# Compressed-attention stage: a fourth score buffer, and the wait for its stored probabilities moved into the attention stage

A Trainium2 kernel in raw Bass, reviewed for correctness before it was run.

## The reference

~~~python
import jax, jax.numpy as jnp
from jax import lax
import numpy as np
D_MODEL = 1024
BATCH = 1
SEQ = 1024
DEPTH = 2
N_MIXERS = 2
NSA_HEADS = 16
NSA_KV_GROUPS = 4
NSA_HEAD_DIM = D_MODEL // NSA_HEADS
NSA_HPG = NSA_HEADS // NSA_KV_GROUPS
NSA_KV_W = NSA_KV_GROUPS * NSA_HEAD_DIM
N_BRANCH = 3
CMP_LEN = 32
CMP_STRIDE = 16
CMP_HIDDEN = NSA_HEAD_DIM
SLC_LEN = 64
SLC_TOPN = 8
WINDOW = 512
Q_BLOCK = 128
FORCE_SCORE = 1.0e4
NEG_BIG = -1.0e30
NSA_SPLITS = [NSA_HEADS * NSA_HEAD_DIM + k * NSA_KV_W for k in range(0, 7)]
NSA_IN_W = NSA_HEADS * NSA_HEAD_DIM + 6 * NSA_KV_W + N_BRANCH * NSA_HEADS
SG_WIDTH = 2 * D_MODEL
SG_GROUPS = 16
SG_GROUP_W = SG_WIDTH // SG_GROUPS
SG_CHUNK = 128
FFN_HIDDEN = 2816
CONV_W = 3
EPS = 1e-6
N_NSA_LAYERS = (DEPTH + 1) // 2
N_SG_LAYERS = DEPTH // 2
kernel_name = "nsa_gmlp_interleaved_convffn_trunk"
def rmsnorm(x, g):
    xf = x.astype(jnp.float32)
    y = xf * lax.rsqrt(jnp.mean(xf * xf, axis=-1, keepdims=True) + EPS)
    return (y * g.astype(jnp.float32)).astype(x.dtype)
def layernorm(x, g, b):
    xf = x.astype(jnp.float32)
    mu = jnp.mean(xf, axis=-1, keepdims=True)
    var = jnp.mean(jnp.square(xf - mu), axis=-1, keepdims=True)
    y = (xf - mu) * lax.rsqrt(var + EPS)
    return (y * g.astype(jnp.float32) + b.astype(jnp.float32)).astype(x.dtype)
def masked_softmax(s, mask):
    s = jnp.where(mask, s.astype(jnp.float32), NEG_BIG)
    m = jnp.max(s, axis=-1, keepdims=True)
    e = jnp.where(mask, jnp.exp(s - m), 0.0)
    den = jnp.sum(e, axis=-1, keepdims=True)
    return e / jnp.maximum(den, 1e-30)
def compress_blocks(k, pe, w1, w2):
    T = k.shape[1]
    n_cmp = (T - CMP_LEN) // CMP_STRIDE + 1
    idx = np.arange(n_cmp)[:, None] * CMP_STRIDE + np.arange(CMP_LEN)[None, :]
    kb = k[:, idx] + pe[None, None, :, None, :]
    kb = jnp.transpose(kb, (0, 1, 3, 2, 4)).reshape(k.shape[0], n_cmp, NSA_KV_GROUPS, CMP_LEN * NSA_HEAD_DIM)
    h = jax.nn.gelu(jnp.einsum('bngf,fh->bngh', kb, w1))
    return jnp.einsum('bngh,hd->bngd', h, w2)
def cmp_to_slc_weights(n_cmp, n_slc):
    cs = np.arange(n_cmp)[:, None] * CMP_STRIDE
    ss = np.arange(n_slc)[None, :] * SLC_LEN
    ov = np.clip(np.minimum(cs + CMP_LEN, ss + SLC_LEN) - np.maximum(cs, ss), 0, None)
    return jnp.asarray(ov.astype(np.float32) / np.float32(CMP_LEN))
def nsa_mixer(x, w_in, cmp_pe, cmp_w1, cmp_w2, w_out):
    B, T, _ = x.shape
    G, HPG, DH = NSA_KV_GROUPS, NSA_HPG, NSA_HEAD_DIM
    scale = DH ** -0.5
    proj = x @ w_in
    q, kc, vc, ks, vs, kw, vw, gl = jnp.split(proj, NSA_SPLITS, axis=-1)
    q = q.reshape(B, T, G, HPG, DH)
    kc, vc, ks, vs, kw, vw = [a.reshape(B, T, G, DH) for a in (kc, vc, ks, vs, kw, vw)]
    gates = jax.nn.sigmoid(gl.astype(jnp.float32)).reshape(B, T, G, HPG, N_BRANCH)
    t = jnp.arange(T)
    kcmp = compress_blocks(kc, cmp_pe[0], cmp_w1[0], cmp_w2[0])
    vcmp = compress_blocks(vc, cmp_pe[1], cmp_w1[1], cmp_w2[1])
    n_cmp = kcmp.shape[1]
    cmp_end = jnp.arange(n_cmp) * CMP_STRIDE + CMP_LEN - 1
    cmp_mask = cmp_end[None, :] <= t[:, None]
    s_cmp = jnp.einsum('btghd,bngd->bghtn', q, kcmp) * scale
    p_cmp = masked_softmax(s_cmp, cmp_mask)
    o_cmp = jnp.einsum('bghtn,bngd->btghd', p_cmp.astype(vcmp.dtype), vcmp)
    n_slc = T // SLC_LEN
    imp = jnp.einsum('bghtn,nj->bgtj', p_cmp, cmp_to_slc_weights(n_cmp, n_slc))
    j = jnp.arange(n_slc)[None, :]
    blk = (t // SLC_LEN)[:, None]
    valid = j <= blk
    forced = (j == 0) | (j == blk) | (j == blk - 1)
    score = jnp.where(valid, imp + jnp.where(forced, FORCE_SCORE, 0.0), -FORCE_SCORE)
    n_sel = min(SLC_TOPN, n_slc)
    _, sel = lax.top_k(score, n_sel)
    ks_blocks = jnp.transpose(ks.reshape(B, n_slc, SLC_LEN, G, DH), (0, 3, 1, 2, 4))
    vs_blocks = jnp.transpose(vs.reshape(B, n_slc, SLC_LEN, G, DH), (0, 3, 1, 2, 4))
    kw_pad = jnp.pad(kw, ((0, 0), (WINDOW, 0), (0, 0), (0, 0)))
    vw_pad = jnp.pad(vw, ((0, 0), (WINDOW, 0), (0, 0), (0, 0)))
    gather = jax.vmap(jax.vmap(lambda blocks, ix: blocks[ix]))
    def block_fn(qb):
        s0 = qb * Q_BLOCK
        tq = s0 + jnp.arange(Q_BLOCK)
        qblk = lax.dynamic_slice_in_dim(q, s0, Q_BLOCK, axis=1)
        sel_b = lax.dynamic_slice_in_dim(sel, s0, Q_BLOCK, axis=2)
        kg = gather(ks_blocks, sel_b).reshape(B, G, Q_BLOCK, n_sel * SLC_LEN, DH)
        vg = gather(vs_blocks, sel_b).reshape(B, G, Q_BLOCK, n_sel * SLC_LEN, DH)
        kpos = (sel_b[..., None] * SLC_LEN + jnp.arange(SLC_LEN)).reshape(B, G, Q_BLOCK, n_sel * SLC_LEN)
        smask = (kpos <= tq[None, None, :, None])[:, :, None]
        s_s = jnp.einsum('bqghd,bgqkd->bghqk', qblk, kg) * scale
        p_s = masked_softmax(s_s, smask).astype(vg.dtype)
        o_s = jnp.einsum('bghqk,bgqkd->bqghd', p_s, vg)
        kwin = lax.dynamic_slice_in_dim(kw_pad, s0, WINDOW + Q_BLOCK, axis=1)
        vwin = lax.dynamic_slice_in_dim(vw_pad, s0, WINDOW + Q_BLOCK, axis=1)
        wpos = s0 - WINDOW + jnp.arange(WINDOW + Q_BLOCK)
        wmask = (wpos[None, :] <= tq[:, None]) & (wpos[None, :] > tq[:, None] - WINDOW) & (wpos[None, :] >= 0)
        s_w = jnp.einsum('bqghd,bkgd->bghqk', qblk, kwin) * scale
        p_w = masked_softmax(s_w, wmask).astype(vwin.dtype)
        o_w = jnp.einsum('bghqk,bkgd->bqghd', p_w, vwin)
        return o_s, o_w
    o_slc, o_win = lax.map(block_fn, jnp.arange(T // Q_BLOCK))
    o_slc = jnp.moveaxis(o_slc, 0, 1).reshape(B, T, G, HPG, DH)
    o_win = jnp.moveaxis(o_win, 0, 1).reshape(B, T, G, HPG, DH)
    o = (gates[..., 0:1] * o_cmp + gates[..., 1:2] * o_slc + gates[..., 2:3] * o_win).astype(x.dtype)
    return o.reshape(B, T, NSA_HEADS * DH) @ w_out
def sg_mixer(x, w_in, ln_g, ln_b, w_sp, b_sp, w_out):
    B, T, _ = x.shape
    z = jax.nn.gelu(x @ w_in)
    u, v = jnp.split(z, 2, axis=-1)
    v = layernorm(v, ln_g, ln_b)
    nc = T // SG_CHUNK
    v = v.reshape(B, nc, SG_CHUNK, SG_GROUPS, SG_GROUP_W)
    causal = jnp.tril(jnp.ones((SG_CHUNK, SG_CHUNK), dtype=bool))
    w = jnp.where(causal[None], w_sp, 0.0).astype(v.dtype)
    mixed = jnp.einsum('gts,bnsgf->bntgf', w, v) + b_sp.T[None, None, :, :, None]
    return (u * mixed.reshape(B, T, SG_WIDTH)) @ w_out
def conv_ffn(x, w_up, conv_w, conv_b, w_down):
    h = x @ w_up
    C = h.shape[-1]
    h = lax.conv_general_dilated(
        h, conv_w.reshape(CONV_W, 1, C).astype(h.dtype), window_strides=(1,),
        padding=[(CONV_W - 1, 0)], dimension_numbers=('NWC', 'WIO', 'NWC'),
        feature_group_count=C) + conv_b
    g, val = jnp.split(h, 2, axis=-1)
    return (jax.nn.silu(g) * val) @ w_down
def setup_inputs(seed: int = 0) -> dict:
    key = jax.random.key(seed)
    ks = jax.random.split(key, 18)
    nrm = jax.random.normal
    f32 = jnp.float32
    D, E, F, DH = D_MODEL, SG_WIDTH, FFN_HIDDEN, NSA_HEAD_DIM
    return {
        "x": nrm(ks[0], (BATCH, SEQ, D), f32),
        "norm_gains": 1.0 + 0.02 * nrm(ks[1], (DEPTH, 4, D), f32),
        "nsa_w_in": nrm(ks[2], (N_NSA_LAYERS, D, NSA_IN_W), f32) * D ** -0.5,
        "nsa_cmp_pe": 0.1 * nrm(ks[3], (N_NSA_LAYERS, 2, CMP_LEN, DH), f32),
        "nsa_cmp_w1": nrm(ks[4], (N_NSA_LAYERS, 2, CMP_LEN * DH, CMP_HIDDEN), f32) * (CMP_LEN * DH) ** -0.5,
        "nsa_cmp_w2": nrm(ks[5], (N_NSA_LAYERS, 2, CMP_HIDDEN, DH), f32) * CMP_HIDDEN ** -0.5,
        "nsa_w_out": nrm(ks[6], (N_NSA_LAYERS, NSA_HEADS * DH, D), f32) * (NSA_HEADS * DH) ** -0.5,
        "sg_w_in": nrm(ks[7], (N_SG_LAYERS, D, 2 * E), f32) * D ** -0.5,
        "sg_ln_g": 1.0 + 0.02 * nrm(ks[8], (N_SG_LAYERS, E), f32),
        "sg_ln_b": 0.02 * nrm(ks[9], (N_SG_LAYERS, E), f32),
        "sg_w_sp": nrm(ks[10], (N_SG_LAYERS, SG_GROUPS, SG_CHUNK, SG_CHUNK), f32) * SG_CHUNK ** -0.5,
        "sg_b_sp": 1.0 + 0.02 * nrm(ks[11], (N_SG_LAYERS, SG_GROUPS, SG_CHUNK), f32),
        "sg_w_out": nrm(ks[12], (N_SG_LAYERS, E, D), f32) * E ** -0.5,
        "ffn_w_up": nrm(ks[13], (DEPTH, D, 2 * F), f32) * D ** -0.5,
        "ffn_conv_w": nrm(ks[14], (DEPTH, CONV_W, 2 * F), f32) * CONV_W ** -0.5,
        "ffn_conv_b": 0.02 * nrm(ks[15], (DEPTH, 2 * F), f32),
        "ffn_w_down": nrm(ks[16], (DEPTH, F, D), f32) * F ** -0.5,
    }
def reference(x, norm_gains, nsa_w_in, nsa_cmp_pe, nsa_cmp_w1, nsa_cmp_w2, nsa_w_out,
              sg_w_in, sg_ln_g, sg_ln_b, sg_w_sp, sg_b_sp, sg_w_out,
              ffn_w_up, ffn_conv_w, ffn_conv_b, ffn_w_down):
    for i in range(DEPTH):
        g = norm_gains[i]
        slot = i // N_MIXERS
        h = rmsnorm(x, g[0])
        if i % N_MIXERS == 0:
            m = nsa_mixer(h, nsa_w_in[slot], nsa_cmp_pe[slot], nsa_cmp_w1[slot],
                          nsa_cmp_w2[slot], nsa_w_out[slot])
        else:
            m = sg_mixer(h, sg_w_in[slot], sg_ln_g[slot], sg_ln_b[slot],
                         sg_w_sp[slot], sg_b_sp[slot], sg_w_out[slot])
        x = x + rmsnorm(m, g[1])
        h = rmsnorm(x, g[2])
        x = x + rmsnorm(conv_ffn(h, ffn_w_up[i], ffn_conv_w[i], ffn_conv_b[i], ffn_w_down[i]), g[3])
    return x
_drawn_inputs = setup_inputs
def setup_inputs(seed=0):
    import zlib
    import numpy as np
    out = dict(_drawn_inputs(seed))
    spreads = {}
    factors = {}
    for name, (base, spread) in spreads.items():
        noise = np.random.default_rng([zlib.crc32(name.encode()), seed]).standard_normal(out[name].shape)
        drawn = base * np.exp(spread * noise) if base else spread * noise
        out[name] = __import__('jax').numpy.asarray(drawn.astype(out[name].dtype))
    for name, factor in factors.items():
        out[name] = (out[name] * factor).astype(out[name].dtype)
    return out
~~~

## The kernel before

This version passed the check below.

Parts that the change does not touch are left out, as marked.

~~~python
from contextlib import ExitStack
import concourse.bass as bass
from concourse import mybir
ALU = mybir.AluOpType
ACT = mybir.ActivationFunctionType
AX = mybir.AxisListType
F32 = mybir.dt.float32
F32R = mybir.dt.float32r
BF16 = mybir.dt.bfloat16
P = 128
D = 1024
T = 1024
NT = T // P
KD = D // P
HALF = 512
EPS = 1e-6
HEADS, GROUPS, DH = 16, 4, 64
HPG = HEADS // GROUPS
SCALE = DH ** -0.5
CMP_LEN, CMP_STRIDE = 32, 16
NCMP = (T - CMP_LEN) // CMP_STRIDE + 1
SLC_LEN, TOPN, WINDOW = 64, 8, 512
NSLC = T // SLC_LEN
FIRST_SEL = TOPN * SLC_LEN // P
FORCE, NEG = 1.0e4, -1.0e30
GATES = 3 * HEADS
KVW = GROUPS * DH
F = 2816
KF = F // P
E = 2 * D
KE = E // P
FM_TILES = (HEADS * DH + 4 * KVW) // P
BASE = 16640
CONST_AT, H_AT, Y_AT, WORK = 0, 4, 68, 100
class Chip:
    def __init__(self, nc, ctx):
        self.nc, self.tensors, self.in_stage = nc, {}, []
        self.banks = ctx.enter_context(nc.psum_tensor("banks", [P, 8, HALF], F32))
# ... lines 39 to 43 left out
        self.gates = self.at("gates", CONST_AT + 1.5, [P, NT, GATES])
        self.hT = [self.at(n, H_AT + 32 * j, [P, KD, T], F32R) for j, n in enumerate(("hT_hi", "hT_lo"))]
        self.y = self.at("y", Y_AT, [P, NT, D])
    def semaphore(self, name):
        self.in_stage.append(self.nc.alloc_semaphore(name=name))
        return self.in_stage[-1]
    def end_stage(self):
        self.nc.clear_and_free_semaphores(self.in_stage)
        self.nc.all_engine_barrier()
        self.in_stage = []
    def at(self, name, kb, shape, dt=F32):
        if name not in self.tensors:
            self.tensors[name] = self.nc.alloc_sbuf_tensor_at(name, shape, dt, offset=BASE + int(kb * 1024))
        return self.tensors[name]
def pair(ap):
# ... lines 59 to 72 left out
class Norm:
    PER_LOAD = 2
    def __init__(self, nc, chip, tag, x_in, x_out=None, post_gain=None, pre_gain=None, y_done=None,
                 x_at=WORK, rest_at=WORK + 32, lag=4, coming=(), coming_after=None):
        sem = lambda n: chip.semaphore(f"{tag}_{n}")
# ... lines 78 to 196 left out
def first_norm_stage(nc, chip, ctx, norm, w_fm):
    coming = [(raw[:], w_fm[c].rearrange("p (k c) -> p k c", k=KD)) for c, raw in enumerate(projection_raw(chip))]
    norm = Norm(nc, chip, coming=coming, **norm)
    filled, cut = (chip.semaphore(f"const_{n}") for n in ("filled", "cut"))
# ... lines 201 to 242 left out
def ffn_stage(nc, chip, ctx, tag, w_up, w_down, conv, norm):
    sem = lambda n: chip.semaphore(f"{tag}_{n}")
    ROUNDS = KF // 2
# ... lines 246 to 453 left out
def gmlp_v_stage(nc, chip, ctx, w_v, v_out, w_u, w_sp):
    sem = lambda n: chip.semaphore(f"v_{n}")
    CHUNKS, PIECES, KP = E // HALF, 4, 2
# ... lines 457 to 582 left out
def gmlp_stage(nc, chip, ctx, w_u, w_down, v_in, ln_g, ln_b, b_sp, norm):
    sem = lambda n: chip.semaphore(f"sg_{n}")
    ROUNDS = KE // 2
# ... lines 586 to 732 left out
                add_down(i, t)
        combine(1, KE - 1)
        dve.wait_ge(y_free, (ROUNDS - 1) * NT + 2)
        norm.vector(dve, before=lambda t: add_down(ROUNDS - 1, t))
    @block.tensor
    def _(pe):
        def gate(c, n):
            pe.wait_ge(up_w_ready, n + 1)
            pe.wait_ge(gelu_done, n)
            feature_major_product(nc, chip, 0, up_hi[c], up_lo[c]).then_inc(u_done, 1)
        def mix(c, n):
            pe.wait_ge(v_loaded[c], (n - c) * 8 + 16)
            pe.wait_ge(mix_biased, n)
            for s in range(NT):
                last = nc.tensor.matmul(banks[:, 2 + s // 4, (s % 4) * P:(s % 4 + 1) * P], vg[c][:, s, :],
                                        w_spT[:, bass.ds(n, 1), :].rearrange("s a t -> s (a t)"), start=True, stop=True)
            last.then_inc(mix_done, 1)
        def up(c, n):
            gate(c, n)
            mix(c, n)
        pe.sem_inc(u_done, 1)
        mix(0, 0)
        pe.wait_ge(rows_loaded, 32)
        pe.wait_ge(sums_kept, 1)
        for g in range(KE):
            last = nc.tensor.matmul(banks[:, 4 + g // 4, (g % 4) * P:(g % 4 + 1) * P], left[:, g * P:(g + 1) * P],
                                    right[:, g * P:(g + 1) * P], start=True, stop=True)
        last.then_inc(spread, 1)
        with pe.Fori(0, ROUNDS - 1) as i:
            up(1, i * 2 + 1)
            up(0, i * 2 + 2)
            down_product(nc, chip, pe, i, p_hi, p_lo, down_hi, down_lo, prod_split, down_w_ready, y_free, down_done)
        up(1, KE - 1)
        down_product(nc, chip, pe, ROUNDS - 1, p_hi, p_lo, down_hi, down_lo, prod_split, down_w_ready, y_free, down_done,
                     a_first=2)
        norm.tensor(pe)
FT_AT, KT_AT, V_AT, SEL_AT, ONEHOT_AT, VC_AT = 68, 116, 148, 164, 166, 174
SLC, WIN = 0, 1
class NsaState:
    def __init__(self, chip):
        self.qT = chip.at("qT", FT_AT, [P, HEADS // 2, T])
        self.cmp_in = chip.at("cmp_in", FT_AT + 32, [P, 2, GROUPS, T // 2])
        self.kT = chip.at("kT", KT_AT, [P, 2, GROUPS, T])
        self.v = chip.at("v_tok", V_AT, [P, NT, 2 * KVW])
        self.selT = chip.at("selT", SEL_AT, [GROUPS * NSLC, T], BF16)
        self.onehot = chip.at("onehot", ONEHOT_AT, [GROUPS * NSLC, GROUPS, T], BF16)
        self.vc = chip.at("vc_split", VC_AT, [NCMP, GROUPS, P], F32R)
def projection_raw(chip):
    return [chip.at(f"proj_raw_{c}", 164 + 4 * j, [P, KD, P]) for j, c in enumerate("ab")]
def nsa_projection_stage(nc, chip, ctx, nsa, w_fm, w_tok):
    sem = lambda n: chip.semaphore(f"proj_{n}")
    loaded, value_loaded = ([sem(f"{n}_{c}") for c in "ab"] for n in ("loaded", "value_loaded"))
    w_hi_done, w_ready, product_done, kept = sem("w_hi_done"), sem("w_ready"), sem("product_done"), sem("kept")
    value_w_hi, value_w_ready = sem("value_w_hi"), sem("value_w_ready")
    raw = projection_raw(chip)
    w_hi = [chip.at(f"proj_hi_{c}", 172 + 8 * j, [P, KD, P], F32R) for j, c in enumerate("ab")]
    w_lo = [chip.at(f"proj_lo_{c}", 176 + 8 * j, [P, KD, P], F32R) for j, c in enumerate("ab")]
    ROUNDS, Q_ROUNDS = FM_TILES // 2, HEADS // 4
    WIDTHS = [KVW, KVW + GATES]
    RAW_AT, HI_AT = (188, 164), (196, 176)
    value_raw = [chip.at(f"proj_value_raw{p}", RAW_AT[p], [P, KD, WIDTHS[p]]) for p in range(2)]
    value_lo = [chip.at(f"proj_value_lo{p}", RAW_AT[p], [P, KD, WIDTHS[p]], F32R) for p in range(2)]
    value_hi = [chip.at(f"proj_value_hi{p}", HI_AT[p], [P, KD, WIDTHS[p]], F32R) for p in range(2)]
    hT_hi, hT_lo = chip.hT
    bank_of = lambda t: (t + 4) % 8
    block = ctx.enter_context(nc.Block())
    @block.sync
    def _(sp):
        def load(c, n):
            sp.dma_start(raw[c][:], w_fm[n].rearrange("p (k c) -> p k c", k=KD)).then_inc(loaded[c], 16)
        def load_values(p):
            sp.dma_start(value_raw[p][:], w_tok[:, KD * KVW * p:KD * (KVW * p + WIDTHS[p])].rearrange(
                "p (k n) -> p k n", k=KD)).then_inc(value_loaded[p], 16)
        load_values(0)
        with sp.Fori(0, ROUNDS - 1) as i:
            for c in range(2):
                sp.wait_ge(w_ready, i * 2 + (c + 1))
                load(c, i * 2 + (c + 2))
        sp.wait_ge(w_ready, FM_TILES)
        sp.wait_ge(product_done, FM_TILES - 1)
        load_values(1)
    @block.scalar
    def _(act):
        def split(c, i, wait=None):
            if wait is not None:
                act.wait_ge(loaded[c], i * 16)
                act.wait_ge(product_done, wait)
            nc.scalar.activation(w_hi[c][:], raw[c][:], ACT.Copy).then_inc(w_hi_done, 1)
        def split_values(p):
            act.wait_ge(value_loaded[p], 16)
            nc.scalar.activation(value_hi[p][:], value_raw[p][:], ACT.Copy).then_inc(value_w_hi, 1)
        def keep(c, i):
            act.wait_ge(product_done, i * 2 + (c + 1))
            nc.scalar.activation(nsa.qT[:, bass.ds(i * 2 + c, 1), :].rearrange("p a t -> p (a t)"),
                                 pair(chip.banks[:, 2 * c:2 * c + 2, :]), ACT.Copy).then_inc(kept, 1)
        def keep_to_compress(c, i):
            act.wait_ge(product_done, i * 2 + (c + 1))
            for g in range(2):
                for parity in range(2):
                    last = nc.scalar.activation(nsa.cmp_in[64 * parity:64 * parity + 64, i - Q_ROUNDS, 2 * c + g, :],
                                                pair(chip.banks[64 * g:64 * g + 64, 2 * c:2 * c + 2, :])[:, parity::2], ACT.Copy)
            last.then_inc(kept, 1)
        def keep_keys(c, i):
            act.wait_ge(product_done, i * 2 + (c + 1))
            for g in range(2):
                for rows in range(2):
                    last = nc.scalar.activation(nsa.kT[64 * rows:64 * rows + 64, i - Q_ROUNDS - 2, 2 * c + g, :],
                                                pair(chip.banks[64 * g:64 * g + 64, 2 * c:2 * c + 2, :]), ACT.Copy)
            last.then_inc(kept, 1)
        def keep_values(p, t):
            act.wait_ge(product_done, FM_TILES + NT * p + t + 1)
            source = chip.banks[:, bank_of(t), 0:WIDTHS[p]]
            last = nc.scalar.activation(nsa.v[:, t, KVW * p:KVW * (p + 1)], source[:, 0:KVW], ACT.Copy)
            if p == 1:
                last = nc.scalar.activation(chip.gates[:, t, :], source[:, KVW:], ACT.Sigmoid)
# ... lines 848 to 857 left out
        for i in range(Q_ROUNDS, ROUNDS):
            for c in range(2):
                if i < Q_ROUNDS + 2:
                    keep_to_compress(c, i)
                else:
                    keep_keys(c, i)
                if i < ROUNDS - 1:
                    split(c, i + 1, wait=i * 2 + c + 1)
        split_values(1)
        for p in range(2):
            for t in range(NT):
                keep_values(p, t)
    @block.gpsimd
    def _(pool):
        with pool.Fori(0, ROUNDS) as i:
            for c in range(2):
                pool.wait_ge(w_hi_done, i * 2 + (c + 1))
                nc.gpsimd.tensor_tensor(w_lo[c][:], raw[c][:], w_hi[c][:].bitcast(F32), ALU.subtract).then_inc(w_ready, 1)
        for p in range(2):
            pool.wait_ge(value_w_hi, p + 1)
            nc.gpsimd.tensor_tensor(value_lo[p][:], value_raw[p][:], value_hi[p][:].bitcast(F32),
                                    ALU.subtract).then_inc(value_w_ready, 1)
    @block.tensor
    def _(pe):
        with pe.Fori(0, ROUNDS) as i:
            for c in range(2):
                pe.wait_ge(w_ready, i * 2 + (c + 1))
                pe.wait_ge(kept, i * 2 + (c + 1))
                feature_major_product(nc, chip, 2 * c, w_hi[c], w_lo[c]).then_inc(product_done, 1)
        for p in range(2):
            pe.wait_ge(value_w_ready, p + 1)
            for t in range(NT):
                if p or t >= 4:
                    pe.wait_ge(kept, 2 + FM_TILES + (t + 1 if p else 0))
                for k in range(KD):
                    for j, (h, w) in enumerate(((hT_hi, value_hi), (hT_hi, value_lo), (hT_lo, value_hi))):
                        last = nc.tensor.matmul(chip.banks[:, bank_of(t), 0:WIDTHS[p]], h[:, k, t * P:(t + 1) * P],
                                                w[p][:, k, :], start=(k == 0 and j == 0), stop=(k == KD - 1 and j == 2))
                last.then_inc(product_done, 1)
def nsa_compressed_stage(nc, chip, ctx, nsa, cmp_pe, cmp_w1, cmp_w2, p_cmp_out):
    sem = lambda n: chip.semaphore(f"cmp_{n}")
    k_loaded, v_loaded, mask_filled, mask_made = (sem(n) for n in ("k_loaded", "v_loaded", "mask_filled", "mask_made"))
    hidden_done, pe_kept, hidden, compressed, kc_ready, vc_hi, vc_ready = (
        sem(n) for n in ("hidden_done", "pe_kept", "hidden", "compressed", "kc_ready", "vc_hi", "vc_ready"))
    scored, biased, topped, expd, masked, inverted, normed, gated = (
        sem(n) for n in ("scored", "biased", "topped", "expd", "masked", "inverted", "normed", "gated"))
    stored = [sem(f"stored{b}") for b in range(2)]
    importance_zeroed, importance_done, step, chosen, sel_turned, sel_kept = (
        sem(n) for n in ("importance_zeroed", "importance_done", "step", "chosen", "sel_turned", "sel_kept"))
    PAIRS, RING, BATCH = CMP_LEN // 2, 3, 2
    BATCHES = (NT - FIRST_SEL) // BATCH
    ORDER = [(FIRST_SEL + s) % NT for s in range(NT)]
    w1 = chip.at("cmp_w1", H_AT, [P, 2, PAIRS, DH])
    w2 = chip.at("cmp_w2", H_AT + 8, [DH, 2, DH])
    pe_in = chip.at("cmp_pe", H_AT + 8.5, [P, 2, PAIRS])
    pe_out = chip.at("cmp_pe_out", H_AT + 8.75, [DH, 2])
    hid = [chip.at(f"cmp_hid_{c}", H_AT + 9 + j, [DH, GROUPS, NCMP]) for j, c in enumerate("kv")]
    kc = chip.at("cmp_k", H_AT + 11, [P, GROUPS, NCMP])
    open_bias = chip.at("cmp_open_bias", H_AT + 12, [P, NT, 64])
    open_mask = chip.at("cmp_open_mask", H_AT + 14, [P, 1, 64])
    valid = chip.at("sel_valid", H_AT + 14.5, [P, NT, NSLC])
    invalid_score = chip.at("sel_invalid", H_AT + 15, [P, NT, NSLC])
    forced = chip.at("sel_forced", H_AT + 15.5, [P, NT, NSLC])
    e = [chip.at(f"cmp_e{b}", H_AT + 16 + 4 * b, [P, HEADS, 64]) for b in range(RING)]
    pg = [chip.at(f"cmp_pg{b}", H_AT + 28 + 4 * b, [P, HEADS, 64]) for b in range(2)]
    negmax, den, inv = (chip.at(f"cmp_{n}", H_AT + 36 + j / 4, [P, RING, HEADS]) for j, n in enumerate(("negmax", "den", "inv")))
    imp = chip.at("cmp_imp", H_AT + 37, [P, NT - FIRST_SEL, GROUPS, 64])
    score, sel = (chip.at(f"cmp_{n}", H_AT + 45 + j, [P, BATCH, GROUPS, NSLC]) for j, n in enumerate(("score", "sel")))
    best = chip.at("cmp_best", H_AT + 47, [P, BATCH, GROUPS, 8])
    banks = chip.banks
    block = ctx.enter_context(nc.Block())
    @block.sync
    def _(sp):
        sp.dma_start(w1[:, 0], cmp_w1[0]).then_inc(k_loaded, 16)
        sp.dma_start(pe_in[:], cmp_pe).then_inc(k_loaded, 16)
        sp.dma_start(w2[:], cmp_w2).then_inc(k_loaded, 16)
        sp.dma_start(w1[:, 1], cmp_w1[1]).then_inc(v_loaded, 16)
        for s, t in enumerate(ORDER):
            sp.wait_ge(gated, s + 1)
            sp.dma_start(p_cmp_out[t * P:(t + 1) * P, :, 0:NCMP], pg[s % 2][:, :, 0:NCMP]).then_inc(stored[s % 2], 16)
        for b in range(2):
            sp.wait_ge(stored[b], 16 * (NT // 2))
    @block.gpsimd
    def _(pool):
        fills = [(open_bias, 0.0), (open_mask, 1.0), (valid, 1.0), (invalid_score, 0.0), (forced, FORCE), (nsa.onehot, 0.0)]
        for m, value in fills:
            nc.gpsimd.memset(m[:], value).then_inc(mask_filled, 1)
        pool.wait_ge(mask_filled, len(fills))
        ended = dict(base=1 - CMP_LEN, pattern=[[P, NT], [-CMP_STRIDE, 64]], channel_multiplier=1)
        begun = dict(base=0, pattern=[[P, NT], [-SLC_LEN, NSLC]], channel_multiplier=1)
        near = dict(base=2 * SLC_LEN - 1, pattern=[[-P, NT], [SLC_LEN, NSLC]], channel_multiplier=-1)
        for m, fill, where in ((open_bias, NEG, ended), (open_mask, 0.0, dict(ended, pattern=[[-CMP_STRIDE, 64]])), (valid, 0.0, begun),
                               (invalid_score, -FORCE, begun), (forced, 0.0, near)):
            nc.gpsimd.affine_select(out=m[:], in_=m[:], compare_op=ALU.is_ge, fill=fill, **where).then_inc(mask_made, 1)
        nc.gpsimd.affine_select(
            out=nsa.onehot[:].rearrange("r g (j k) -> r g j k", k=SLC_LEN),
            in_=nsa.onehot[:].rearrange("r g (j k) -> r g j k", k=SLC_LEN), compare_op=ALU.not_equal, fill=1.0,
            base=0, pattern=[[-NSLC, GROUPS], [-1, NSLC], [0, SLC_LEN]], channel_multiplier=1).then_inc(mask_made, 1)
        pool.wait_ge(mask_made, 6)
        nc.gpsimd.memset(forced[:, :, 0:1], FORCE).then_inc(mask_made, 1)
        for s, t in enumerate(ORDER):
            view = e[s % RING][:, :, 0:NCMP]
            if t == 0:
                pool.wait_ge(expd, s + 1)
                nc.gpsimd.tensor_tensor(view, view, open_mask[:, :, 0:NCMP].broadcast_to([P, HEADS, NCMP]),
                                        ALU.mult).then_inc(masked, 1)
            pool.wait_ge(inverted, s + 1)
            nc.gpsimd.tensor_tensor(view, view, inv[:, s % RING, :].unsqueeze(2).broadcast_to([P, HEADS, NCMP]),
                                    ALU.mult).then_inc(normed, 1)
            pool.wait_ge(normed, s + 1)
            if s >= 2:
                pool.wait_ge(stored[s % 2], 16 * (s // 2))
            gate = chip.gates[:, t, :].rearrange("p (h c) -> p h c", c=3)[:, :, 0:1]
            nc.gpsimd.tensor_tensor(pg[s % 2][:, :, 0:NCMP], view, gate.broadcast_to([P, HEADS, NCMP]),
                                    ALU.mult).then_inc(gated, 1)
    @block.tensor
    def _(pe):
        for j in range(2):
            if j == 0:
                pe.wait_ge(k_loaded, 48)
            else:
                pe.wait_ge(v_loaded, 16)
            for l in range(PAIRS):
                last_pair = l + CMP_STRIDE // 2 * (NCMP - 1) + 1
                nc.tensor.matmul(banks[0:DH, 2 * j, 0:GROUPS * NCMP].rearrange("p (g n) -> p g n", g=GROUPS), w1[:, j, l, :],
                                 nsa.cmp_in[:, j, :, l:last_pair:CMP_STRIDE // 2], start=(l == 0), stop=(l == PAIRS - 1))
                last = nc.tensor.matmul(banks[0:DH, 2 * j + 1, 0:1], w1[:, j, l, :], pe_in[:, j, l:l + 1],
                                        start=(l == 0), stop=(l == PAIRS - 1))
            last.then_inc(hidden_done, 1)
        pe.wait_ge(hidden, 1)
# ... lines 988 to 994 left out
        def scores(s):
            b, t = s % 2, ORDER[s]
            if s >= 2:
                pe.wait_ge(biased, s - 1)
            for j in range(HEADS // 2):
                for a in range(2):
                    rows = slice(64 * a, 64 * a + 64)
                    last = nc.tensor.matmul(banks[:, 2 * b + a, 64 * j:64 * j + NCMP],
                                            nsa.qT[rows, j, t * P:(t + 1) * P], kc[rows, j // 2, :], start=True, stop=True)
            last.then_inc(scored, 1)
        def turn_selection(batch):
            pe.wait_ge(chosen, batch + 1)
            for x in range(BATCH):
                if batch > 0:
                    pe.wait_ge(sel_kept, (batch - 1) * BATCH + x + 1)
                nc.tensor.transpose(banks[0:GROUPS * NSLC, 6 + x % 2, 0:P], sel[:, x].rearrange("p g j -> p (g j)"),
                                    chip.ident[:]).then_inc(sel_turned, 1)
# ... lines 1012 to 1016 left out
    def _(act):
# ... lines 1018 to 1024 left out
        value = banks[0:NCMP, 5, 0:KVW].rearrange("n (g d) -> n g d", d=DH)
        nc.scalar.activation(nsa.vc[:, :, 0:DH], value, ACT.Copy).then_inc(vc_hi, 1)
        def keep_selection(batch):
            for x in range(BATCH):
                t = FIRST_SEL + batch * BATCH + x
                act.wait_ge(sel_turned, batch * BATCH + x + 1)
                nc.scalar.activation(nsa.selT[:, t * P:(t + 1) * P], banks[0:GROUPS * NSLC, 6 + x % 2, 0:P],
                                     ACT.Copy).then_inc(sel_kept, 1)
        for s in range(NT):
            b = s % RING
            act.wait_ge(topped, s + 1)
            for h in range(HEADS):
                view = e[b][:, h, 0:NCMP]
                last = nc.scalar.activation(view, view, ACT.Exp, bias=negmax[:, b, h:h + 1], accum_out=den[:, b, h:h + 1])
# ... lines 1039 to 1042 left out
    def _(dve):
# ... lines 1044 to 1054 left out
        value = banks[0:NCMP, 5, 0:KVW].rearrange("n (g d) -> n g d", d=DH)
        nc.vector.tensor_tensor(nsa.vc[:, :, DH:P], value, nsa.vc[:, :, 0:DH].bitcast(F32), ALU.subtract).then_inc(vc_ready, 1)
        dve.wait_ge(mask_made, 7)
        dve.wait_ge(importance_zeroed, 1)
        def shift(s):
            b, t = s % RING, ORDER[s]
            dve.wait_ge(scored, s + 1)
            if s >= RING:
                dve.wait_ge(gated, s - RING + 1)
                if s - RING < NT - FIRST_SEL:
                    dve.wait_ge(importance_done, s - RING + 1)
            for a in range(2):
                last = nc.vector.scalar_tensor_tensor(
                    out=e[b][:, a:HEADS:2, 0:NCMP],
                    in0=banks[:, 2 * (s % 2) + a, :].rearrange("p (j n) -> p j n", n=64)[:, :, 0:NCMP],
                    scalar=SCALE, in1=open_bias[:, t:t + 1, 0:NCMP].broadcast_to([P, HEADS // 2, NCMP]),
                    op0=ALU.mult, op1=ALU.add)
            last.then_inc(biased, 1)
            dve.wait_ge(biased, s + 1)
            nc.vector.tensor_reduce(negmax[:, b, :], e[b][:, :, 0:NCMP], AX.X, ALU.max, negate=True).then_inc(topped, 1)
        def invert(s):
            b = s % RING
            if ORDER[s] == 0:
                dve.wait_ge(masked, 1)
# ... lines 1079 to 1083 left out
        def weigh(s):
            dve.wait_ge(normed, s + 1)
            nc.vector.tensor_reduce(imp[:, s, :, 0:NCMP], e[s % RING][:, :, 0:NCMP].rearrange("p (g h) n -> p g n h", g=GROUPS),
                                    AX.X, ALU.add).then_inc(importance_done, 1)
        def select(batch):
            mine = slice(batch * BATCH, batch * BATCH + BATCH)
            tiles = slice(FIRST_SEL + batch * BATCH, FIRST_SEL + batch * BATCH + BATCH)
            dve.wait_ge(importance_done, batch * BATCH + BATCH)
            quads = imp[:, mine].rearrange("p t g (j c) -> p (t g) j c", c=4)
            s = score[:].rearrange("p t g j -> p (t g) j")
# ... lines 1094 to 1098 left out
            for m, op in ((forced, ALU.add), (valid, ALU.mult), (invalid_score, ALU.add)):
                then(nc.vector.tensor_tensor(score[:], score[:], m[:, tiles, :].unsqueeze(2).broadcast_to([P, BATCH, GROUPS, NSLC]), op))
            for x in range(BATCH):
                for g in range(GROUPS):
                    last = nc.vector.max(best[:, x, g, :], score[:, x, g, :])
            then(last)
            if batch:
                dve.wait_ge(sel_turned, BATCH * batch)
            for x in range(BATCH):
                for g in range(GROUPS):
                    last = nc.vector.match_replace(sel[:, x, g, :], best[:, x, g, :], score[:, x, g, :], 1e30)
            then(last)
            nc.vector.tensor_scalar(sel[:], sel[:], 1e29, NEG, ALU.is_lt, ALU.mult).then_inc(chosen, 1)
        for s in range(NT + 2):
# ... lines 1113 to 1116 left out
            if 0 <= s - 2 < NT - FIRST_SEL:
                weigh(s - 2)
            if s >= 4 and (s - 3) % BATCH == 0 and (s - 3) // BATCH <= BATCHES:
                select((s - 3) // BATCH - 1)
def attention_plan():
    jobs = [(branch, i) for i in range(NT) for branch in (SLC, WIN)]
# ... lines 1123 to 1128 left out
def nsa_attention_stage(nc, chip, ctx, nsa, p_cmp_in, oT):
    sem = lambda n: chip.semaphore(f"att_{n}")
    jobs, tiles, TILES = attention_plan()
    JOBS, HEAD_JOBS = len(jobs), len(jobs) * HPG
    PARTS, PART_AT = ((0, 2), (2, 4), (4, NT)), (None, 3, 16)
    need = {2 * first: p for p, (first, _) in enumerate(PARTS)}
    LAG = 2
# ... lines 1136 to 1144 left out
    vS = chip.at("att_v", 100, [P, 2, NT, P], F32R)
    pT_hi = [chip.at(f"att_pT_hi{b}", kb, [P, HALF], F32R) for b, kb in enumerate((108, 110, 205.5))]
    pT_lo = [chip.at(f"att_pT_lo{b}", 112 + 2 * b, [P, HALF], F32R) for b in range(2)]
    vc = chip.at("att_vc", 176, [NCMP, P], F32R)
    gates = chip.at("att_gates", 176.5, [P, NT, HPG, 3])
    prob = [chip.at("att_p_slc", 177, [P, HPG, T]), chip.at("att_p_win", 193, [P, HPG, WINDOW + P])]
    pc = [chip.at(f"att_p_cmp{b}", 203 + b, [P, HPG, 64]) for b in range(2)]
    negmax, den, inv = (chip.at(f"att_{n}", 205 + j / 8, [P, 8]) for j, n in enumerate(("negmax", "den", "inv")))
    upper = chip.at("att_upper", VC_AT, [P, HALF])[64:P]
    banks = chip.banks
    block = ctx.enter_context(nc.Block())
    def key_range(branch, i):
        return (0 if branch == SLC else max(0, i - WINDOW // P)) * P, (i + 1) * P
    NARROW = HPG * len([1 for branch, i in jobs if (i + 1) * P <= HALF])
    def first_bank(m):
        return m % 4 if m < NARROW else 2 * (m % 2)
    def slot(m):
        return banks[:, first_bank(m):first_bank(m) + (1 if m < NARROW else 2), :]
    def slot_user(m):
        if m < NARROW:
            return max(m - 4, -1)
        return m - 2 if m - 2 >= NARROW else NARROW - 3 + 2 * (m - NARROW)
    def beside(J, h):
        if J == 0 or h == 0:
            return []
        n = len(tiles[J - 1])
        return tiles[J - 1][n * (h - 1) // (HPG - 1):n * h // (HPG - 1)]
    def walk(score, soften, tile):
        made = 0
        for m in range(HEAD_JOBS):
            J, h = divmod(m, HPG)
            while made < min(max(m + 2, min(m + 4, NARROW)), HEAD_JOBS):
                score(*divmod(made, HPG))
                made += 1
            soften(J, h)
            for n, key in beside(J, h):
                tile(J - 1, n, key)
        for n, key in tiles[JOBS - 1]:
            tile(JOBS - 1, n, key)
    def folds_before(J, n):
        branch, i = jobs[J]
        return i - 1 if branch == SLC and i >= 1 and n == tiles[J][0][0] + LAG else None
    def nothing(*_):
        pass
    def heads(g, m):
        return g * HEAD_JOBS + (m + 2)
    def keys(g, n):
        return g * TILES + (n + 2)
    def queries(g, i):
        return g * NT + (i + 2)
    @block.sync
    def _(sp):
        with sp.Fori(0, GROUPS) as g:
            for i in range(NT):
                before = tiles[2 * (i - 2)][-1][0] if i >= 2 else -1
                sp.wait_ge(turned, keys(g, before))
                sp.dma_start(pc[i % 2][:, :, 0:NCMP], p_cmp_in[i * P:(i + 1) * P, bass.ds(g * HPG, HPG), 0:NCMP]
                             ).then_inc(pc_loaded[i % 2], 16)
    @block.scalar
    def _(act):
        for count in (expd, hi_done, upper_kept):
            act.sem_inc(count, 1)
        with act.Fori(0, GROUPS) as g:
            act.wait_ge(scored, heads(g, -1))
            act.wait_ge(multiplied, keys(g, -1))
            def high_parts(p):
                tokens, tiles_of = slice(PARTS[p][0] * P, PARTS[p][1] * P), slice(*PARTS[p])
                def round_q(a):
                    rows = slice(64 * a, 64 * a + 64)
                    nc.scalar.activation(qS[rows, a:HPG:2, tokens], nsa.qT[rows, bass.ds(g * 2, 2), tokens],
                                         ACT.Copy, scale=SCALE).then_inc(q_hi, 1)
                def round_k():
                    nc.scalar.activation(kS_hi[:, :, tokens], nsa.kT[:, :, bass.ds(g, 1), tokens].rearrange("p b g t -> p b (g t)"),
                                         ACT.Copy).then_inc(k_hi, 1)
                def round_v():
                    for b in range(2):
                        last = nc.scalar.activation(vS[:, b, tiles_of, 0:DH], nsa.v[:, tiles_of, bass.ds(g * DH + b * KVW, DH)], ACT.Copy)
                    last.then_inc(v_hi, 1)
                return [round_k, lambda: round_q(0), lambda: round_q(1), round_v]
            for step in high_parts(0):
                step()
            beside_head = {PART_AT[p] + x: step for p in range(1, len(PARTS)) for x, step in enumerate(high_parts(p))}
            def soften(J, h):
                branch, i = jobs[J]
                m = J * HPG + h
                lo, hi = key_range(branch, i)
                act.wait_ge(maxed, heads(g, m))
                if J >= 2:
                    act.wait_ge(turned, keys(g, tiles[J - 2][-1][0]))
                nc.scalar.activation(prob[branch][:, h, 0:hi - lo], pair(slot(m))[:, 0:hi - lo], ACT.Exp,
                                     bias=negmax[:, m % 8:m % 8 + 1], accum_out=den[:, m % 8:m % 8 + 1]).then_inc(expd, 1)
                if m in beside_head:
                    beside_head[m]()
            def tile(J, n, key):
                rows = P if key is not None else NCMP
                act.wait_ge(turned, keys(g, n))
                act.wait_ge(multiplied, keys(g, max(n - 3, -1)))
                nc.scalar.activation(pT_hi[n % 3][0:rows, :], banks[0:rows, 4 + n % 2, :], ACT.Copy).then_inc(hi_done, 1)
                if folds_before(J, n) is not None:
# ... lines 1244 to 1251 left out
    def _(pool):
        pool.sem_inc(scaled, 1)
        with pool.Fori(0, GROUPS) as g:
            def low_k(p):
                tokens = slice(PARTS[p][0] * P, PARTS[p][1] * P)
                pool.wait_ge(k_hi, g * len(PARTS) + (p + 1))
                nc.gpsimd.tensor_tensor(kS_lo[:, :, tokens], nsa.kT[:, :, bass.ds(g, 1), tokens].rearrange("p b g t -> p b (g t)"),
                                        kS_hi[:, :, tokens].bitcast(F32), ALU.subtract).then_inc(k_lo, 1)
            low_k(0)
# ... lines 1261 to 1273 left out
    def _(dve):
        for count in (maxed, inverted, lo_done, folded):
            dve.sem_inc(count, 1)
        with dve.Fori(0, GROUPS) as g:
# ... lines 1278 to 1280 left out
            dve.wait_ge(multiplied, keys(g, -1))
            nc.vector.tensor_copy(vc[:], nsa.vc[:, bass.ds(g, 1), :].rearrange("n g d -> n (g d)").bitcast(F32)).then_inc(group_copied, 1)
            def low_parts(p):
                tokens, tiles_of = slice(PARTS[p][0] * P, PARTS[p][1] * P), slice(*PARTS[p])
                def low_q(a):
                    own, other = slice(64 * a, 64 * a + 64), slice(64 - 64 * a, P - 64 * a)
                    dve.wait_ge(q_hi, (g * len(PARTS) + p) * 2 + (a + 1))
                    nc.vector.scalar_tensor_tensor(
                        out=qS[other, a:HPG:2, tokens], in0=nsa.qT[own, bass.ds(g * 2, 2), tokens], scalar=SCALE,
                        in1=qS[own, a:HPG:2, tokens].bitcast(F32), op0=ALU.mult, op1=ALU.subtract).then_inc(q_lo, 1)
                def low_v():
                    dve.wait_ge(v_hi, g * len(PARTS) + (p + 1))
                    for b in range(2):
                        last = nc.vector.tensor_tensor(vS[:, b, tiles_of, DH:P], nsa.v[:, tiles_of, bass.ds(g * DH + b * KVW, DH)],
                                                       vS[:, b, tiles_of, 0:DH].bitcast(F32), ALU.subtract)
                    last.then_inc(v_lo, 1)
# ... lines 1297 to 1333 left out
    def _(pe):
        for count in (scored, turned, multiplied):
            pe.sem_inc(count, 1)
        with pe.Fori(0, GROUPS) as g:
            pe.wait_ge(group_copied, g * 2 + 2)
            pending = []
            def score(J, h):
# ... lines 1341 to 1351 left out
                for c, at in enumerate(range(lo, hi, HALF)):
# ... lines 1353 to 1359 left out
                    if choice and at < i * P:
                        width = min(end, i * P) - at
                        last = nc.tensor.matmul(out[:, 0:width], nsa.selT[:, i * P:(i + 1) * P],
                                                nsa.onehot[:, bass.ds(g, 1), at:at + width].rearrange("r g k -> r (g k)"),
                                                start=False, stop=not diagonal)
                    if oldest:
# ... lines 1366 to 1402 left out
def nsa_output_stage(nc, chip, ctx, oT, w_out, norm):
    sem = lambda n: chip.semaphore(f"out_{n}")
# ... lines 1405 to 1467 left out
def build(nc, a, out):
    scratch = lambda name, shape: nc.dram_tensor(name, shape, F32, kind="Internal").ap()
    x_mid = [scratch(f"x_mid{j}", (T, D)) for j in range(3)]
    p_cmp = scratch("p_cmp", (T, HEADS, 64))
    v_normed = scratch("v_normed", (T, E))
    gain = lambda layer, j: a["norm_gains"][4 * layer + j:4 * layer + j + 1, :]
    with ExitStack() as whole:
        chip = Chip(nc, whole)
        nsa = NsaState(chip)
        oT = chip.at("oT", 4, [P, KD, T])
        def stage(build_stage, *args, **kwargs):
# ... lines 1479 to 1481 left out
        stage(first_norm_stage, dict(tag="norm0", x_in=a["x"], pre_gain=gain(0, 0)), a["nsa_w_fm"])
        stage(nsa_projection_stage, nsa, a["nsa_w_fm"], a["nsa_w_tok"])
        stage(nsa_compressed_stage, nsa, a["cmp_pe"], a["cmp_w1"], a["cmp_w2"], p_cmp)
        stage(nsa_attention_stage, nsa, p_cmp, oT)
        stage(nsa_output_stage, oT, a["nsa_w_out"],
              norm=dict(tag="norm1", x_in=a["x"], x_out=x_mid[0], post_gain=gain(0, 1), pre_gain=gain(0, 2),
# ... lines 1488 to 1497 left out
def lay_out(i):
# ... lines 1499 to 1501 left out
    w_in = i["nsa_w_in"][0]
    q, kc, vc, ks, vs, kw, vw, gl = np.split(w_in, [HEADS * DH + k * KVW for k in range(7)], axis=1)
    piece = lambda w: w.reshape(KD, P, -1).transpose(1, 0, 2).reshape(P, -1)
    columns = lambda w: flat(w.reshape(KD, P, -1, P).transpose(2, 1, 0, 3).reshape(-1, P, KD * P))
# ... lines 1506 to 1509 left out
    return {
# ... lines 1511 to 1513 left out
        "nsa_w_tok": flat(np.concatenate([piece(vs), piece(np.concatenate([vw, gl], axis=1))], axis=1)),
        "cmp_pe": flat(i["nsa_cmp_pe"][0].reshape(2, CMP_LEN // 2, P).transpose(2, 0, 1)),
        "cmp_w1": flat(i["nsa_cmp_w1"][0].reshape(2, CMP_LEN // 2, P, DH).transpose(0, 2, 1, 3)),
        "cmp_w2": flat(i["nsa_cmp_w2"][0].transpose(1, 0, 2)),
        "nsa_w_out": i["nsa_w_out"][0],
# ... lines 1519 to 1529 left out
def kernel(**inputs):
# ... lines 1531 to 1535 left out
    args = {name[3:]: nc.dram_tensor(name, v.shape, mybir.dt.from_np(v.dtype), kind="ExternalInput").ap()
            for name, v in arrays.items()}
    out = nc.dram_tensor("out", (T, D), F32, kind="ExternalOutput").ap()
# ... lines 1539 to 1542 left out
~~~

## The change

The compressed stage now rings its score tiles through four buffers instead of three, so the vector engine can run one query tile further ahead of the gating step. The two semaphores that count the stores of the gated probabilities become long-lived members of `NsaState`. The compressed stage no longer sits out the latency of its last two stores. The attention stage's sync engine waits for them just before it first loads the probabilities back from DRAM.

~~~diff
--- before.py
+++ after.py
@@ -775,8 +775,9 @@
         self.kT = chip.at("kT", KT_AT, [P, 2, GROUPS, T])
         self.v = chip.at("v_tok", V_AT, [P, NT, 2 * KVW])
         self.selT = chip.at("selT", SEL_AT, [GROUPS * NSLC, T], BF16)
         self.onehot = chip.at("onehot", ONEHOT_AT, [GROUPS * NSLC, GROUPS, T], BF16)
+        self.p_cmp_stored = [chip.nc.alloc_semaphore(name=f"p_cmp_stored{b}") for b in range(2)]
         self.vc = chip.at("vc_split", VC_AT, [NCMP, GROUPS, P], F32R)
 def projection_raw(chip):
     return [chip.at(f"proj_raw_{c}", 164 + 4 * j, [P, KD, P]) for j, c in enumerate("ab")]
 def nsa_projection_stage(nc, chip, ctx, nsa, w_fm, w_tok):
@@ -900,12 +901,12 @@
     hidden_done, pe_kept, hidden, compressed, kc_ready, vc_hi, vc_ready = (
         sem(n) for n in ("hidden_done", "pe_kept", "hidden", "compressed", "kc_ready", "vc_hi", "vc_ready"))
     scored, biased, topped, expd, masked, inverted, normed, gated = (
         sem(n) for n in ("scored", "biased", "topped", "expd", "masked", "inverted", "normed", "gated"))
-    stored = [sem(f"stored{b}") for b in range(2)]
+    stored = nsa.p_cmp_stored
     importance_zeroed, importance_done, step, chosen, sel_turned, sel_kept = (
         sem(n) for n in ("importance_zeroed", "importance_done", "step", "chosen", "sel_turned", "sel_kept"))
-    PAIRS, RING, BATCH = CMP_LEN // 2, 3, 2
+    PAIRS, RING, BATCH = CMP_LEN // 2, 4, 2
     BATCHES = (NT - FIRST_SEL) // BATCH
     ORDER = [(FIRST_SEL + s) % NT for s in range(NT)]
     w1 = chip.at("cmp_w1", H_AT, [P, 2, PAIRS, DH])
     w2 = chip.at("cmp_w2", H_AT + 8, [DH, 2, DH])
@@ -917,9 +918,9 @@
     open_mask = chip.at("cmp_open_mask", H_AT + 14, [P, 1, 64])
     valid = chip.at("sel_valid", H_AT + 14.5, [P, NT, NSLC])
     invalid_score = chip.at("sel_invalid", H_AT + 15, [P, NT, NSLC])
     forced = chip.at("sel_forced", H_AT + 15.5, [P, NT, NSLC])
-    e = [chip.at(f"cmp_e{b}", H_AT + 16 + 4 * b, [P, HEADS, 64]) for b in range(RING)]
+    e = [chip.at(f"cmp_e{b}", H_AT + kb, [P, HEADS, 64]) for b, kb in enumerate((16, 20, 24, 41))]
     pg = [chip.at(f"cmp_pg{b}", H_AT + 28 + 4 * b, [P, HEADS, 64]) for b in range(2)]
     negmax, den, inv = (chip.at(f"cmp_{n}", H_AT + 36 + j / 4, [P, RING, HEADS]) for j, n in enumerate(("negmax", "den", "inv")))
     imp = chip.at("cmp_imp", H_AT + 37, [P, NT - FIRST_SEL, GROUPS, 64])
     score, sel = (chip.at(f"cmp_{n}", H_AT + 45 + j, [P, BATCH, GROUPS, NSLC]) for j, n in enumerate(("score", "sel")))
@@ -934,10 +935,8 @@
         sp.dma_start(w1[:, 1], cmp_w1[1]).then_inc(v_loaded, 16)
         for s, t in enumerate(ORDER):
             sp.wait_ge(gated, s + 1)
             sp.dma_start(p_cmp_out[t * P:(t + 1) * P, :, 0:NCMP], pg[s % 2][:, :, 0:NCMP]).then_inc(stored[s % 2], 16)
-        for b in range(2):
-            sp.wait_ge(stored[b], 16 * (NT // 2))
     @block.gpsimd
     def _(pool):
         fills = [(open_bias, 0.0), (open_mask, 1.0), (valid, 1.0), (invalid_score, 0.0), (forced, FORCE), (nsa.onehot, 0.0)]
         for m, value in fills:
@@ -1193,8 +1192,10 @@
     def queries(g, i):
         return g * NT + (i + 2)
     @block.sync
     def _(sp):
+        for b in range(2):
+            sp.wait_ge(nsa.p_cmp_stored[b], 16 * (NT // 2))
         with sp.Fori(0, GROUPS) as g:
             for i in range(NT):
                 before = tiles[2 * (i - 2)][-1][0] if i >= 2 else -1
                 sp.wait_ge(turned, keys(g, before))
~~~

## The check

The check is the build for the chip, then a run in the instruction-level simulator with its race detector on. The run must end, and the outputs must be finite and agree with the reference within bounds. The ways it can end:

A. it passes
B. a data race: two accesses to the same memory (SBUF, PSUM or DRAM) that nothing orders, a PSUM bank conflict among them
C. a semaphore race: a wait that different increments can meet, or an increment or clear that is not ordered with a wait and can change what the wait sees
D. deadlock or hang: instructions wait on each other for ever, whether the build finds the cycle, the simulator stops, or the run times out
E. NaN or inf turns up in an output or on the way
F. wrong values: finite, but they differ from the reference by more than the check allows
G. a read of memory that was never written or still holds another tile's data, or an access out of bounds
H. the build refuses the kernel: no space, an operand or instruction that the hardware rules do not allow, or a check of the builder such as low-precision accumulation
I. the chip stops the program with an error

## The review, before the run

**Fourth ring buffer.** Offsets are in KB relative to `H_AT`.
- `imp` is [P, 4, 4, 64] fp32, 4 KB, at 37–41. `score` starts at 45. The new `e[3]`, 4 KB at 41–45, fits exactly.
- `negmax`, `den` and `inv` grow to 4·16·4 = 256 bytes, which is their 0.25 KB spacing. Safe.

**Ring reuse.** `shift(s)` waits `gated >= s-3` and, for s = 4..7, `importance_done >= s-3`.
- Gating of tile s-4 follows its exp, inversion and normalising, so `negmax`, `den`, `inv` and `e` are free for reuse.
- `weigh(s-4)` runs at loop step s-2, before `shift(s)`, so there is no cycle. `shift(7)` needs `importance_done` 4, given by `weigh(3)` at step 5.
- The mask for t = 0 falls on s = 4, `e[0]`, consistently on every engine. Safe.

**Semaphore counts.** Each `p_cmp_stored[b]` gets four stores of 16, so 64, and the attention stage waits for 16·4.
- Pool waits for 16·(s//2) before it refills `pg[s % 2]`, and only one store per semaphore is in flight.
- The pair is not in `in_stage`, so `end_stage` does not clear it under a live DMA. It is used once, so leaving it at 64 harms nothing visible. Safe.

**DRAM.** SP waits on both counts before its first load of `p_cmp_in`. Write before read is ordered.

**The SBUF source of the last stores.** This deserves the least trust. The removed waits also proved that the DMAs had finished reading `pg`. Pool's last waits reach only 48 on each semaphore, so stores s = 6 (`pg[0]`) and s = 7 (`pg[1]`) can be in flight when the stage ends. `all_engine_barrier` orders engines, and SP reaches it having only issued the DMAs. As the Trainium skill's DMA page says, only the full semaphore count shows that a transfer is done.

Absolute positions: `pg[0]` is at 32–36 and `pg[1]` at 36–40. The attention stage's map is:
- `oT` 4–36, `qT` 68–100, `vS` 100–108, `pT_hi[0]`, `pT_hi[1]` and `pT_lo` 108–116
- `kT` 116–148, `v` 148–164, `selT` and `onehot` 164–174, `vc_split` 174–176
- the remaining attention buffers 176–207.5

The definitions of `qS`, `kS_hi` and `kS_lo` are not shown. Their indexing implies 16 + 8 + 8 = 32 KB, and the only free span is 36–68. One of them therefore covers 36–40, the bytes of `pg[1]`.

**Who writes there, and after what.**
- ACT starts `high_parts(0)` after `scored` and `multiplied` reach 1, which PE pre-increments. It then writes `kS_hi` and `qS` for tokens 0:256.
- Pool's `low_k(0)` waits only for `k_hi`.
- None of these follows `sp.wait_ge(nsa.p_cmp_stored[b], ...)`, which holds SP alone. Whichever tensor starts at 36, its part 0 writes the first KB of `pg[1]` with no order against the DMA read.

The window is real in time too. Gating s = 7 is nearly the last work of the stage. Its store moves 128·16·63·4 = 516,096 bytes in 252-byte runs, about 1.2 µs at the fabric rate on top of roughly 2 µs fixed cost. ACT begins right after the barrier. A bad overlap would corrupt `p_cmp` rows 384–511 (t = 3).

**`pg[0]` against `oT`.** The shared bytes are `oT`'s last feature tile, written only for the last group, after many `pc` loads that follow SP's wait. Probably ordered.

The remaining way to pass is that the block exit or barrier drains DMA queues. The explicit wait in the old code argues against that.

Chances: A 12%, B 78%, C 2%, D 1%, E 1%, F 4%, G 1%, H 1%, I 0%.
Forecast: B

## The result

The version read memory that it had not written, or went out of bounds.

~~~text
RuntimeError: Attempt to read data for sbuf tensor cmp_pg1_1095 (id: 57) accessed memory that's potentially conflicting with
  - att_q_1765 (line 56, 
~~~

## The repair

A later version passed the same check. Against the failing version:

~~~diff
--- before.py
+++ after.py
@@ -913,20 +913,20 @@
     pe_in = chip.at("cmp_pe", H_AT + 8.5, [P, 2, PAIRS])
     pe_out = chip.at("cmp_pe_out", H_AT + 8.75, [DH, 2])
     hid = [chip.at(f"cmp_hid_{c}", H_AT + 9 + j, [DH, GROUPS, NCMP]) for j, c in enumerate("kv")]
     kc = chip.at("cmp_k", H_AT + 11, [P, GROUPS, NCMP])
     open_bias = chip.at("cmp_open_bias", H_AT + 12, [P, NT, 64])
     open_mask = chip.at("cmp_open_mask", H_AT + 14, [P, 1, 64])
     valid = chip.at("sel_valid", H_AT + 14.5, [P, NT, NSLC])
     invalid_score = chip.at("sel_invalid", H_AT + 15, [P, NT, NSLC])
     forced = chip.at("sel_forced", H_AT + 15.5, [P, NT, NSLC])
-    e = [chip.at(f"cmp_e{b}", H_AT + kb, [P, HEADS, 64]) for b, kb in enumerate((16, 20, 24, 41))]
-    pg = [chip.at(f"cmp_pg{b}", H_AT + 28 + 4 * b, [P, HEADS, 64]) for b in range(2)]
+    e = [chip.at(f"cmp_e{b}", H_AT + kb, [P, HEADS, 64]) for b, kb in enumerate((24, 28, 32, 41))]
+    pg = [chip.at(f"cmp_pg{b}", H_AT + 16 + 4 * b, [P, HEADS, 64]) for b in range(2)]
     negmax, den, inv = (chip.at(f"cmp_{n}", H_AT + 36 + j / 4, [P, RING, HEADS]) for j, n in enumerate(("negmax", "den", "inv")))
     imp = chip.at("cmp_imp", H_AT + 37, [P, NT - FIRST_SEL, GROUPS, 64])
     score, sel = (chip.at(f"cmp_{n}", H_AT + 45 + j, [P, BATCH, GROUPS, NSLC]) for j, n in enumerate(("score", "sel")))
     best = chip.at("cmp_best", H_AT + 47, [P, BATCH, GROUPS, 8])
     banks = chip.banks
     block = ctx.enter_context(nc.Block())
     @block.sync
     def _(sp):
         sp.dma_start(w1[:, 0], cmp_w1[0]).then_inc(k_loaded, 16)
~~~

## Why

The cause is the removal of `sp.wait_ge(stored[b], 16 * (NT // 2))` from the end of the compressed stage while `pg[1]` kept its address. The wait reappears in the attention stage, but it holds only the sync engine.

**Which read.** In the code shown, only the store `sp.dma_start(p_cmp_out[...], pg[s % 2][:, :, 0:NCMP])` reads `cmp_pg1`. Before gating s = 7, Pool waits for `stored[1]` to reach 16·3 = 48, so the stores of s = 1, 3 and 5 are finished. Nothing in the stage waits for the step from 48 to 64. The read in the message is therefore the store of s = 7, which is query tile (4 + 7) mod 8 = 3.

**Which bytes.** `H_AT` is 4, so `pg[1]` at `H_AT + 28 + 4` occupies KB 36–40. The message names `att_q` as the conflicting tensor. Its definition is left out. The indexing of `qS`, `kS_hi` and `kS_lo` implies 16 + 8 + 8 KB, which fills the one free span, 36–68. If so, an `att_q` that touches 36–40 must start at 36.

**Order of events.**
1. SP issues the last store and reaches the end of the stage without waiting for it.
2. `all_engine_barrier` brings the engines together, but it does not wait for the DMA.
3. In the attention stage ACT waits for `scored` and `multiplied` to reach 1. PE has already raised both by `pe.sem_inc(count, 1)`.
4. ACT runs `high_parts(0)`, whose `round_q` writes `qS`.
5. The store's read of `cmp_pg1` meets bytes that now belong to `att_q`, and the simulator refuses it.

Meanwhile SP sits at `sp.wait_ge(nsa.p_cmp_stored[b], 16 * (NT // 2))`. That wait protects the DRAM reads of `p_cmp_in`, but not `pg[1]`, the SBUF source of the last store, against the writes of `att_q`.

**The repair.** The line that cures it is the new address of `pg`: `H_AT + 16 + 4 * b`, KB 20–28. Those bytes lie under `oT` (4–36), in its fifth and sixth 4 KB feature tiles. With two tiles per group they would be written in the third group's trip. The attention output needs the compressed probabilities that SP loads only after its wait, so that write should come after both stores. The lines that write `oT` and wait for `pc_loaded` are left out, so the passing run has to stand for that part of the chain. On this reading it is a real ordering, not a silenced check.

The new addresses of `e[0]` to `e[2]` make room. `e[2]` now holds KB 36–40, under `att_q`. The passing run accepts that: in the code shown only engines touch `e`, and SP reaches the barrier only after `gated` has reached 8, by when the last use of `e[2]`, for s = 6, is done.

`pg[0]` was already under `oT`, in its last tile. The message does not name it, and its move is not needed for this message.

The fourth ring slot, `e[3]` at 41, the long-lived `p_cmp_stored` pair and SP's new wait all remain in the passing version. They are not the fault. Restoring the two removed waits with four buffers should also cure it, at the cost of the latency (not run).

**Not settled.** The message is cut after `line 56, `, so it does not show which `att_q` write took the bytes, or whether other tensors were listed.

## On a chip

It could do harm on a chip: in the code shown, nothing orders the last store's read of `pg[1]` before the writes of `att_q`, and the Trainium skill's DMA page says only the full semaphore count means that a transfer is done. If a write wins, parts of `p_cmp` rows 384–511 receive scaled query values or their rounding residuals in place of gated probabilities, finite, and nothing in the code shown would report it. How often that would happen is not shown, as no chip run appears.

## The review in hindsight

The review named the cause but chose B, where the result is G, to which it gave 1%. The deciding step was "`all_engine_barrier` orders engines, and SP reaches it having only issued the DMAs", followed by the count of 48 against 64 and by placing the free span 36–68 over `pg[1]`. It also held that SP's new wait binds SP alone, which is what the message bears out.

The letter went wrong because the overlap was treated only as two unordered accesses. The two accesses go through different tensors, `cmp_pg1` and an attention tensor, that share an address. The simulator refuses a plain DMA's read of SBUF bytes that another tensor has taken over, so once the write comes first, the read itself stops the run. The review's own estimate, about 2 µs of fixed cost plus 1.2 µs of transfer against an ACT that starts right after the barrier, left room for that order.

Its clearances of the ring, the semaphore counts and the DRAM order agree with the repair, which leaves all three in place.

## What to carry to other kernels

When a wait for a DMA store is moved later, list everything it ordered: among others the data at the destination, the reuse of the source buffer, and the clearing or reuse of its semaphore. A barrier between engines does not show that a DMA already issued by the sync engine has finished reading, so a later write by another engine to the source bytes, through whatever tensor, must be ordered after a wait that proves the DMA complete, such as one for its full semaphore count. Where such a wait is deferred, find the next writer of the source bytes and check that it depends on that wait; if it does not, move the source, and check the last accesses of whatever takes its old place in the same way.
